# A change to a kernel

A Trainium2 kernel in raw Bass. Each change is traced through the code before it is run; then its result is given, and at the end why.

## The inputs

From the reference program:

~~~python
D_MODEL = 1024
BATCH = 1
SEQ = 2048
DEPTH = 2
DEC_BATCH = 1
DEC_SEQ = 32
PAST_LEN = 2048
CHUNK = 64
Q_BLOCK = 128
HEAD_DIM = 64
D_MIX = D_MODEL
A_WIDTH = D_MIX // 2
A_HEADS = A_WIDTH // HEAD_DIM
A_KV_HEADS = A_HEADS // 4
A_GROUP = A_HEADS // A_KV_HEADS
IDX_HEADS = A_HEADS
IDX_DIM = HEAD_DIM
IDX_W_SCALE = (IDX_HEADS * IDX_DIM) ** -0.5
TOPK_MAX = 256
B_WIDTH = D_MIX // 4
B_HEADS = B_WIDTH // HEAD_DIM
C_WIDTH = D_MIX // 4
C_HEADS = C_WIDTH // HEAD_DIM
ROPE_THETA = 10000.0
EPS = 1e-6
_SIZES = (A_WIDTH, A_KV_HEADS * HEAD_DIM, A_KV_HEADS * HEAD_DIM, A_WIDTH,
          IDX_HEADS * IDX_DIM, IDX_DIM, IDX_HEADS,
          B_WIDTH, B_WIDTH, B_WIDTH, B_WIDTH,
          C_WIDTH, C_WIDTH, C_WIDTH, C_WIDTH)
SPLIT_IDX = tuple(int(s) for s in np.cumsum(_SIZES)[:-1])
N_IN = int(sum(_SIZES))
kernel_name = 'hymba_dsa_hgrn2_retention_stream_step'
_drawn_inputs = setup_inputs
def setup_inputs(seed: int = 0) -> dict:
    key = jax.random.key(seed)
    ks = jax.random.split(key, 16)
    nrm = jax.random.normal
    f32 = jnp.float32
    return {
        'x_prompt': nrm(ks[0], (BATCH, SEQ, D_MODEL), f32),
        'x_sample': nrm(ks[1], (DEC_BATCH, DEC_SEQ, D_MODEL), f32),
        'cache_k': nrm(ks[2], (DEPTH, DEC_BATCH, PAST_LEN, A_KV_HEADS, HEAD_DIM), f32),
        'cache_v': nrm(ks[3], (DEPTH, DEC_BATCH, PAST_LEN, A_KV_HEADS, HEAD_DIM), f32),
        'cache_idx_k': nrm(ks[4], (DEPTH, DEC_BATCH, PAST_LEN, IDX_DIM), f32),
        'state_hgrn': 0.5 * nrm(ks[5], (DEPTH, DEC_BATCH, B_HEADS, HEAD_DIM, HEAD_DIM), f32),
        'state_ret': 4.0 * nrm(ks[6], (DEPTH, DEC_BATCH, C_HEADS, HEAD_DIM, HEAD_DIM), f32),
        'norm_g': 1.0 + 0.02 * nrm(ks[7], (DEPTH, D_MODEL), f32),
        'w_in': nrm(ks[8], (DEPTH, D_MODEL, N_IN), f32) * (D_MODEL ** -0.5),
        'q_norm_g': 1.0 + 0.02 * nrm(ks[9], (DEPTH, HEAD_DIM), f32),
        'k_norm_g': 1.0 + 0.02 * nrm(ks[10], (DEPTH, HEAD_DIM), f32),
        'hgrn_lb_logits': 0.5 * nrm(ks[11], (DEPTH, B_WIDTH), f32),
        'hgrn_norm_g': 1.0 + 0.02 * nrm(ks[12], (DEPTH, HEAD_DIM), f32),
        'ret_norm_g': 1.0 + 0.02 * nrm(ks[13], (DEPTH, HEAD_DIM), f32),
        'w_out': nrm(ks[14], (DEPTH, D_MIX, D_MODEL), f32) * (D_MIX ** -0.5),
    }
def setup_inputs(seed=0):
    import zlib
    import numpy as np
    out = dict(_drawn_inputs(seed))
    spreads = {}
    factors = {'q_norm_g': 27.395, 'hgrn_norm_g': 7.044, 'ret_norm_g': 6.365}
    for name, (base, spread) in spreads.items():
        noise = np.random.default_rng([zlib.crc32(name.encode()), seed]).standard_normal(out[name].shape)
        drawn = base * np.exp(spread * noise) if base else spread * noise
        out[name] = __import__('jax').numpy.asarray(drawn.astype(out[name].dtype))
    for name, factor in factors.items():
        out[name] = (out[name] * factor).astype(out[name].dtype)
    return out
~~~

## The kernel

This version passes the check below. Parts that the changes do not touch are left out, as marked.

~~~python
from contextlib import ExitStack
import numpy as np
import concourse.bass as bass
from concourse import mybir
F32 = mybir.dt.float32
BF16 = mybir.dt.bfloat16
I32 = mybir.dt.int32
ALU = mybir.AluOpType
ACT = mybir.ActivationFunctionType
AX_X = mybir.AxisListType.X
P = 128
HD = 64
# ... lines 13 to 18 left out
WIN = 32
# ... lines 20 to 22 left out
GROUPS = [("bqf", 512), ("big", 512), ("cqk", 512), ("cvg", 512), ("iq", 512), ("kvi", 328), ("aq", 512), ("ag", 512)]
GI = {n: i for i, (n, _) in enumerate(GROUPS)}
GOFF = {n: sum(w for _, w in GROUPS[:i]) for i, (n, _) in enumerate(GROUPS)}
N_IN = sum(w for _, w in GROUPS)
NG = len(GROUPS)
PJ_BANKS = 4
# ... lines 29 to 31 left out
class Steps:
    def __init__(self, eng, sem, base=0):
        self.eng, self.sem, self.base, self.n = eng, sem, base, 0
    def __call__(self, ins):
        self.n += 1
        ins.then_inc(self.sem, 1)
        self.eng.wait_ge(self.sem, self.base + self.n)
# ... lines 39 to 53 stand in the diff
        return nc.dram_tensor(name, shape, F32, kind="Internal").ap()
    kT_d, ikT_d = scratch("kT_d", [P, SEQ + TS]), scratch("ikT_d", [P, SEQ + TS])
    qT_d, iqT_d = scratch("qT_d", [NBLK, P, 4 * P]), scratch("iqT_d", [NBLK, P, 4 * P])
    iw_d, y_d = scratch("iw_d", [NBLK, P, 8]), scratch("y_d", [NBLK, P, D])
    def rows(b):
        return (b * P, P) if b < NB else (SEQ, TS)
    def recurrent_half(l, sem):
# ... lines 61 to 67 stand in the diff
            lrow = sb("lrow", [P, 2, P])
            ksc = sb("ksc", [P, 2, 4])
            gt = sb("gt", [P, 2, 2])
            bmask = sb("bmask", [P, P])
            ng = sb("ng", [P, DC])
            qg, kg = sb("qg", [P, HD]), sb("kg", [P, HD])
            hg, rg = sb("hg", [P, HD]), sb("rg", [P, HD])
            x = sb("x", [P, D])
            hT = sb("hT", [P, DC, P])
            bqf = sb("bqf", [P, 4, P])
            bi, egb, gb = sb("bi", [P, 256]), sb("egb", [P, 256]), sb("gb", [P, 256])
            cv, egc, gc = sb("cv", [P, 256]), sb("egc", [P, 256]), sb("gc", [P, 256])
# ... lines 80 to 102 left out
            sqa, junk = sb("sqa", [P, 512]), sb("junk", [P, D], BF16)
            def ps(name):
                return ctx.enter_context(nc.psum_tensor(name, [P, 512], F32))
            PJ = [ps(f"PJ{i}") for i in range(PJ_BANKS)]
            TR = [ps("TR0"), ps("TR1")]
            ATT, OU = ps("ATT"), ps("OU")
            trv = [t[:].rearrange("p (c t) -> p c t", c=4) for t in TR]
            consts, states_in, x_in = sem("consts"), sem("states_in"), sem("x_in")
            w_in_s = [sem(f"w_{n}") for n, _ in GROUPS]
# ... lines 112 to 135 left out
            def _(sp):
                def load_x(b):
                    r0, T = rows(b)
                    sp.dma_start(x[0:T, :], xs[l, r0:r0 + T, :]).then_inc(x_in, 16)
                load_x(0)
                for d, s in ((rope[:], c_rope[:, :, :]), (causal[:], c_causal[:, :]), (dmat[:], c_dmat[:, :, :]),
                             (lrow[:], c_lrow[:, :, :]), (ksc[:], c_ksc[:, :, :]), (gt[:], c_gt[:, :, :]),
                             (bmask[:], c_bmask[:, :]), (ng[:], norm_g[l, :, :]),
# ... lines 144 to 151 stand in the diff
                    o0 = r0 if b < NB else 0
                    if b == NB:
                        sp.wait_ge(sh_ok, 2 * NB)
                        for j in range(4):
                            sp.dma_start(hg_p[l, j, :, :], S2[64 * (j % 2):64 * (j % 2) + 64, j // 2, 64 * (j % 2):64 * (j % 2) + 64]).then_inc(st_st, 16)
                            sp.dma_start(rt_p[l, j, :, :], R2[64 * (j % 2):64 * (j % 2) + 64, j // 2, 64 * (j % 2):64 * (j % 2) + 64]).then_inc(st_st, 16)
# ... lines 158 to 161 left out
                    if b < NB:
# ... lines 163 to 195 left out
            def _(pe):
                mm = nc.tensor.matmul
                def transposes(dst, src, T):
                    for c, s in enumerate(src):
                        last = nc.tensor.transpose(dst[:, c, 0:T], s, ident[0:T, 0:T])
                    return last
                def x_transposes(t):
                    pe.wait_ge(h_ok, t + 1)
                    for half in range(2):
# ... lines 205 to 209 left out
                        for c in range(4):
                            k = 4 * half + c
                            last = nc.tensor.transpose(trv[bank][:, c, :], x[:, k * P:(k + 1) * P], ident[:])
                        last.then_inc(xT_ok, 1)
                def project(t, T, n):
                    g = GI[n]
                    wd = GROUPS[g][1]
                    if not isinstance(t, int) or t > 0 or g >= PJ_BANKS:
                        pn = GROUPS[(g - PJ_BANKS) % NG][0]
                        tt = t if g >= PJ_BANKS else t - 1
                        if pn in ACT_G:
                            pe.wait_ge(act_read, tt * len(ACT_G) + ACT_G[pn])
                        if pn in DVE_G:
# ... lines 223 to 230 stand in the diff
                    pe.wait_ge(hT_ok, 2 * t + 2)
                    project(t, T, "bqf")
                    project(t, T, "big")
                    pe.wait_ge(act_read, t * len(ACT_G) + ACT_G["bqf"])
                    wait(pe, hT_ok, 2 * t + 2)
# ... lines 236 to 244 left out
                    for p in range(2):
                        last = nc.tensor.transpose(TR[0][0:T, p * P:(p + 1) * P], k2T[:, p, 0:T], ident[:])
                    last.then_inc(k2t_ok, 1)
                    for h in (0, 2, 1, 3):
                        p, r = h // 2, slice(64 * (h % 2), 64 * (h % 2) + 64)
                        if h == 1:
                            last.then_inc(even_heads, 1)
                            pe.wait_ge(even_heads, 2 * t + 1)
                        for i in reversed(range(T // WIN)):
                            m = (WIN, 2 * WIN, P, P)[i]
                            q = qe if i == 0 else qw
                            last = mm(ATT[0:m, h * P + i * WIN:h * P + (i + 1) * WIN], kt[r, p, i, 0:m],
                                      q[r, p, i * WIN:(i + 1) * WIN], start=True, stop=True)
                    last.then_inc(atth_ok, 1)
# ... lines 259 to 262 left out
                    if isinstance(t, int) and t == NB:
# ... lines 264 to 268 left out
                    for h in (0, 2, 1, 3):
                        p, r = h // 2, slice(64 * (h % 2), 64 * (h % 2) + 64)
                        if h == 1:
                            last.then_inc(even_heads, 1)
                            pe.wait_ge(even_heads, 2 * t + 2)
                        last = mm(ATT[0:T, h * P:h * P + T], cqkT[r, 2 + p, 0:T], cqkT[r, p, 0:T], start=True, stop=True)
                    last.then_inc(attr_ok, 1)
# ... lines 276 to 280 left out
                    recurrence(T, cqs, R2, attr, cv, cks, or_ok)
                    project(t, T, "aq")
                    pe.wait_ge(ki_ok, t + 1)
                    for c, s in enumerate((ak, ik2)):
                        last = nc.tensor.transpose(trv[0][:, c, 0:T], s[0:T, :], ident[0:T, 0:T])
                    last.then_inc(kiT_ok, 1)
# ... lines 287 to 295 left out
                def recurrence(T, q, state, att, v, kend, done):
                    for p in range(2):
                        mm(OU[0:T, p * P:(p + 1) * P], q[:, p, 0:T], state[:, p, :], start=(p == 0), stop=False)
                    for h in range(4):
                        mm(OU[0:T, h * HD:(h + 1) * HD], att[0:T, h, 0:T], v[0:T, h * HD:(h + 1) * HD],
                           start=False, stop=(h == 3))
                    for p in range(2):
                        ke = kend[0:T, p, :] if len(kend.shape) == 3 else kend[0:T, p * P:(p + 1) * P]
                        last = mm(OU[:, 256 + p * P:256 + (p + 1) * P], ke, v[0:T, p * P:(p + 1) * P], start=True, stop=True)
                    last.then_inc(done, 1)
# ... lines 306 to 308 left out
                if NB > 1:
                    with pe.Fori(1, NB) as t:
                        block_of(t, P)
                block_of(NB, TS)
            @block.scalar
            def _(act):
                A = nc.scalar.activation
                def front(t, T):
                    act.wait_ge(x_in, 16 * t + 16)
                    A(junk[0:T, :], x[0:T, :], ACT.Square, accum_out=ssx[0:T, :]).then_inc(x_sq, 1)
                    act.wait_ge(x_rs, t + 1)
                    A(x[0:T, :], x[0:T, :], ACT.Copy, scale=rsx[0:T, 0:1]).then_inc(h_ok, 1)
                def read_proj(t, n):
                    act.wait_ge(proj, t * NG + GI[n] + 1)
                def block_of(t, T):
                    pj = {n: PJ[GI[n] % PJ_BANKS] for n in GI}
                    read_proj(t, "bqf")
                    wait(act, bqfT_ok, t)
                    A(bqf[0:T, :, :], pj["bqf"][0:T, :].rearrange("p (c n) -> p c n", c=4), ACT.Copy).then_inc(act_read, 1)
                    read_proj(t, "big")
                    wait(act, oh_ok, t)
                    A(bi[0:T, :], pj["big"][0:T, 0:256], ACT.Copy)
                    wait(act, yb_ok, 2 * t)
                    A(egb[0:T, :], pj["big"][0:T, 256:512], ACT.Exp, scale=-1.0).then_inc(act_read, 1)
                    act.wait_ge(bqfT_ok, t + 1)
                    A(ef[:, :, 0:T], trv[0][:, 2:4, 0:T], ACT.Exp, scale=-1.0).then_inc(ef_ok, 1)
                    A(bqT[:, :, 0:T], trv[0][:, 0:2, 0:T], ACT.Copy).then_inc(bq_copied, 1)
                    act.wait_ge(f_ok, t + 1)
                    A(fT[:, :, 0:T], fT[:, :, 0:T], ACT.Ln).then_inc(lf_ok, 1)
# ... lines 338 to 340 left out
                    A(qe[:, :, 0:T], bT[:, :, 0:T], ACT.Exp).then_inc(eb_ok, 1)
                    if T > WIN:
                        A(qw[:, :, WIN:T], bw[:, :, WIN:T], ACT.Exp).then_inc(eb_ok, 1)
                    else:
                        A(qw[:, :, 0:T], bT[:, :, 0:T], ACT.Exp).then_inc(eb_ok, 1)
                    for p in range(2):
                        A(k2T[:, p, 0:T], bT[:, p, 0:T], ACT.Exp, scale=-1.0, bias=bT[:, p, T - 1:T])
                        for i in range(T // WIN):
                            ref = 0.0 if i == 0 else bT[:, p, i * WIN - 1:i * WIN]
                            A(kt[:, p, i, 0:(i + 1) * WIN], bT[:, p, 0:(i + 1) * WIN], ACT.Exp, scale=-1.0, bias=ref)
                    A(elast[:], bT[:, :, T - 1], ACT.Exp).then_inc(kt_ok, 1)
                    read_proj(t, "cvg")
                    wait(act, or_ok, t)
                    A(cv[0:T, :], pj["cvg"][0:T, 0:256], ACT.Copy)
                    wait(act, yb_ok, 2 * t)
                    A(egc[0:T, :], pj["cvg"][0:T, 256:512], ACT.Exp, scale=-1.0).then_inc(act_read, 1)
                    act.wait_ge(cqkT_ok, t + 1)
                    wait(act, attr_ok, t)
                    A(cqkT[:, :, 0:T], trv[1][:, :, 0:T], ACT.Copy).then_inc(cqkT_c, 1)
                    act.wait_ge(k2t_ok, t + 1)
                    A(k2[0:T, :, :], TR[0][0:T, 0:256].rearrange("p (c n) -> p c n", c=2), ACT.Copy).then_inc(k2_ok, 1)
                    act.wait_ge(oh_ok, t + 1)
                    wait(act, msoh, 2 * t)
                    A(sqo[0:T, :], OU[0:T, 0:256], ACT.Square).then_inc(sqo_ok, 1)
# ... lines 365 to 367 left out
                    A(av[0:T, :], kvi[0:T, 128:256], ACT.Copy)
                    A(iw[0:T, :], kvi[0:T, 320:328], ACT.Copy, scale=IDX_W_SCALE).then_inc(av_ok, 1)
                    wait(act, msk, t)
                    A(sqk[0:T, :], kvi[0:T, 0:128], ACT.Square).then_inc(sqk_ok, 1)
                    act.wait_ge(iqT_ok, t + 1)
                    wait(act, st_iq, 16 * t)
                    A(iqT[:, :, 0:T], trv[1][:, :, 0:T], ACT.Copy).then_inc(iqT_c, 1)
                    act.wait_ge(or_ok, t + 1)
                    act.wait_ge(msoh, 2 * t + 1)
                    A(sqo[0:T, :], OU[0:T, 0:256], ACT.Square).then_inc(sqo_ok, 1)
# ... lines 378 to 380 left out
                    A(sqa[0:T, :], pj["aq"][0:T, :], ACT.Square).then_inc(act_read, 1)
# ... lines 382 to 385 left out
                    A(kiT[:, :, 0:T], trv[0][:, 0:2, 0:T], ACT.Copy).then_inc(kiT_c, 1)
                    read_proj(t, "ag")
                    wait(act, dve_read, t * len(DVE_G))
                    A(ega[0:T, :], pj["ag"][0:T, :], ACT.Exp, scale=-1.0).then_inc(act_read, 1)
                    act.wait_ge(aqT_ok, t + 1)
                    wait(act, st_q, 16 * t)
                    A(qT[:, :, 0:T], trv[1][:, :, 0:T], ACT.Copy).then_inc(aqT_c, 1)
# ... lines 393 to 397 left out
                if NB > 1:
                    with act.Fori(1, NB) as t:
                        block_of(t, P)
                block_of(NB, TS)
            @block.gpsimd
            def _(pool):
                def rsqrt(src_ok, done, out, in_, value):
                    pool.wait_ge(src_ok, value)
                    nc.gpsimd.tensor_tensor(out, in_, mhalf[0:in_.shape[0], 0:in_.shape[1]], ALU.pow).then_inc(done, 1)
# ... lines 407 to 416 left out
                if NB > 1:
                    with pool.Fori(1, NB) as t:
                        block_of(t, P)
                block_of(NB, TS)
            @block.vector
            def _(dve):
                V = nc.vector
                def bc(ap, shape, axis):
                    return ap.unsqueeze(axis).broadcast_to(shape)
# ... lines 426 to 428 left out
                def rotate(step, t, T, src, dst, nh, read=(), done=()):
# ... lines 430 to 432 left out
                    d4 = dst.rearrange("p (h g d) -> p h g d", g=2, d=HALF)
# ... lines 434 to 454 left out
                def block_of(t, T):
                    base = t * DVE_STEPS if isinstance(t, int) else dve.snap(t * DVE_STEPS)
                    n = [0]
                    def step(ins, done=None, value=None):
                        if done is not None:
                            ins.then_inc(done, 1)
# ... lines 461 to 463 left out
                        ins.then_inc(dve_step, 1)
# ... lines 465 to 469 left out
                    pj = {g: PJ[GI[g] % PJ_BANKS] for g in GI}
# ... lines 471 to 487 left out
                    step(V.tensor_tensor(gb3, gb3, bc(hg[0:T, :], h3, 1), ALU.mult))
# ... lines 489 to 518 left out
                    step(V.tensor_tensor(gc3, gc3, bc(rg[0:T, :], h3, 1), ALU.mult))
# ... lines 520 to 523 left out
                    for i in range(nw):
                        m = (i + 1) * WIN
                        tw = slice(i * WIN, m)
# ... lines 527 to 556 left out
                    step(V.tensor_tensor(k3, k3, bc(kg[0:T, :], [T, 2, HD], 1), ALU.mult))
# ... lines 558 to 566 left out
                    step(V.tensor_tensor(a3, a3, bc(qg[0:T, :], [T, 8, HD], 1), ALU.mult))
# ... lines 568 to 579 left out
                def x_mean_square(t):
                    dve.wait_ge(x_sq, t + 1)
                    V.tensor_scalar(ssx[:], ssx[:], 1.0 / D, EPS, ALU.mult, ALU.add).then_inc(x_ms, 1)
                def x_to_hT(t):
                    for half in range(2):
                        dve.wait_ge(xT_ok, 2 * t + half + 1)
                        V.tensor_tensor(hT[:, 4 * half:4 * half + 4, :], trv[1 - half],
                                        ng[:, 4 * half:4 * half + 4].unsqueeze(2).broadcast_to([P, 4, P]),
# ... lines 588 to 601 left out
                if NB > 1:
                    with dve.Fori(1, NB) as t:
                        block_of(t, P)
                block_of(NB, TS)
    def attention_half(l, sem):
        with ExitStack() as ctx:
            def sb(name, shape, dt=F32):
                return ctx.enter_context(nc.sbuf_tensor(name, shape, dt))
            wo = sb("w_out_sb", [P, DC, D])
            kT = [sb("kT_p", [P, SEQ]), sb("kT_s", [P, PAST + TS])]
# ... lines 612 to 618 stand in the diff
            WMAX = max(SEQ, PAST + TS)
            sc = [sb("sc0", [P, WMAX]), sb("sc1", [P, WMAX])]
            rl = sb("rl", [P, 4, 512])
            mneg = [sb("mneg0", [P, WMAX], BF16), sb("mneg1", [P, WMAX], BF16)]
            glo, ghi = sb("glo", [P, WMAX], BF16), sb("ghi", [P, WMAX], BF16)
            junk = sb("junkb", [P, 512], BF16)
            iqT, iw = sb("iqTb", [P, 2, 4 * P]), sb("iwb", [P, 2, 8])
            qT, qTb = sb("qTf", [P, 2, 4 * P]), sb("qTh", [P, 2, 4 * P], BF16)
            yt, xr = sb("yt", [P, 2, D]), sb("xr", [P, 2, D])
            pt = sb("pt", [P, 4, 512])
            oT = sb("oT", [P, 2, 512])
            yT = sb("yTb", [P, DC, P])
            on, rs = sb("on", [P, 512]), sb("rs", [P, 8])
            mxt, mx = sb("mxt", [P, 8, 5]), sb("mx", [P, 8])
            md = sb("md", [P, 8, P], BF16)
            small = {n: sb(n, [P, 1]) for n in "vmax vmin rng mid cnt dlt lo hi chi need".split()}
            stp = sb("stp", [P, NIT + 1])
# ... lines 636 to 642 stand in the diff
            def keys_of(b):
                return (0, (b + 1) * P, K_P) if b < NB else (1, PAST + TS, K_S)
            def searched(b):
                _, W, K = keys_of(b)
                return W > K
            def tiles(W):
                return [(c, min(512, W - c)) for c in range(0, W, 512)]
            def key_blocks(W):
                return [(c, min(P, W - c)) for c in range(0, W, P)]
            def before(b, f):
                return sum(f(i) for i in range(b))
            def n_idx(b):
                return 8 * len(tiles(keys_of(b)[1])) if searched(b) else 0
            def n_qk(b):
                return 8 * len(tiles(keys_of(b)[1]))
            def n_main(b):
                return 2 * len(key_blocks(keys_of(b)[1]))
            block = ctx.enter_context(nc.Block())
            @block.sync
            def _(sp):
                def go(d, src, name):
                    sp.dma_start(d, src).then_inc(s[name], 16)
                def load_idx(b):
                    r0, T = rows(b)
                    if b >= 2:
                        sp.wait_ge(s["idx_ok"], before(b - 1, n_idx))
                        sp.wait_ge(s["acc_ok"], before(b - 1, n_idx))
                    go(iqT[:, b % 2, 0:4 * T], iqT_d[b, :, 0:4 * T], f"b_iq{b % 2}")
                    go(iw[0:T, b % 2, :], iw_d[b, 0:T, :], f"b_iq{b % 2}")
                def load_q(b):
                    r0, T = rows(b)
                    if b >= 2:
                        sp.wait_ge(s["qkt_ok"], before(b - 1, n_main))
                        sp.wait_ge(s["qb_ok"], b - 1)
                        sp.wait_ge(s["yX_ok"], b - 1)
                    go(qT[:, b % 2, 0:4 * T], qT_d[b, :, 0:4 * T], f"b_q{b % 2}")
                    go(yt[0:T, b % 2, :], y_d[b, 0:T, :], f"b_y{b % 2}")
                    if b >= 2:
                        sp.wait_ge(s[f"b_st{b % 2}"], 16 * (b // 2))
                    go(xr[0:T, b % 2, :], xs[l, r0:r0 + T, :], f"b_x{b % 2}")
                load_idx(0)
                load_q(0)
                go(kT[0][:], kT_d[:, 0:SEQ], "b_kp")
                go(ikT[0][:], ikT_d[:, 0:SEQ], "b_kp")
                for h in range(2):
                    go(va[0][:, :, h, 0:HD], v_p[l, :, h * HD:(h + 1) * HD].rearrange("(b p) d -> p b d", p=P), "b_vp")
# ... lines 689 to 704 stand in the diff
                        load_idx(b + 2)
                    if b >= 1:
                        q0, Tq = rows(b - 1)
                        sp.wait_ge(s["res_ok"], 2 * b)
                        go(xs[l + 1, q0:q0 + Tq, :], xr[0:Tq, (b - 1) % 2, :], f"b_st{(b - 1) % 2}")
# ... lines 710 to 712 left out
                go(xs[l + 1, r0:r0 + T, :], xr[0:T, (NBLK - 1) % 2, :], f"b_st{(NBLK - 1) % 2}")
                sp.wait_ge(s["b_st0"], 16 * ((NBLK + 1) // 2))
                sp.wait_ge(s["b_st1"], 16 * (NBLK // 2))
            @block.tensor
            def _(pe):
                mm = nc.tensor.matmul
                uses = [[], []]
                def bank(half, reader):
                    n = len(uses[half])
                    if n >= 2:
# ... lines 723 to 741 stand in the diff
                                r = slice(64 * half, 64 * half + 64)
                                n += 1
                                ps = bank(half, (s["max_ok"], n))
                                mm(ps[0:T, 0:wd], qTb[r, b % 2, p * T:(p + 1) * T], kTb[c][r, c0:c0 + wd],
                                   start=True, stop=True).then_inc(s["qk_ok"], 1)
                def indexer(b):
                    c, W, _ = keys_of(b)
                    T = rows(b)[1]
                    if not searched(b):
# ... lines 751 to 756 stand in the diff
                                r = slice(64 * half, 64 * half + 64)
                                n += 1
                                ps = bank(half, (s["relu_ok"], n))
                                mm(ps[0:T, 0:wd], iqT[r, b % 2, p * T:(p + 1) * T], ikT[c][r, c0:c0 + wd],
                                   start=True, stop=True).then_inc(s["idx_ok"], 1)
                def attention(b):
                    c, W, _ = keys_of(b)
# ... lines 764 to 768 left out
                    if b == 0:
                        pe.wait_ge(s["b_vp"], 32)
                    if b == NB:
                        pe.wait_ge(s["b_vs"], 64)
                    base = before(b, n_main)
                    steps = [(k0, kw, kv) for k0, kw in key_blocks(W) for kv in range(2)]
                    def logits(i):
                        k0, kw, kv = steps[i]
                        r = slice(64 * kv, 64 * kv + 64)
                        ps = bank(kv, (s["exp_ok"], base + i + 1))
                        mm(ps[0:kw, 0:4 * T], kT[c][r, k0:k0 + kw], qT[r, b % 2, 0:4 * T], start=True, stop=False)
                        mm(ps[0:kw, 0:4 * T], mneg[b % 2][0:T, k0:k0 + kw], identb[0:T, :, 0:T], start=False, stop=False)
                        mm(ps[0:kw, 0:4 * T], onesb[0:T, 0:kw], md[0:T, 4 * kv:4 * kv + 4, 0:T],
                           start=False, stop=True).then_inc(s["qkt_ok"], 1)
                    def values(i):
                        k0, kw, kv = steps[i]
                        pe.wait_ge(s["exp_ok"], base + i + 1)
                        mm(PV[kv][:, 0:4 * T], va[c][0:kw, k0 // P, kv, :], pt[0:kw, (base + i) % 4, 0:4 * T],
# ... lines 787 to 794 left out
                def out_transposes(b):
# ... lines 796 to 799 left out
                    for kv in range(2):
                        for p in range(4):
                            last = nc.tensor.transpose(X[kv][0:T, p * P:(p + 1) * P], oT[:, kv, p * T:(p + 1) * T], ident[:])
                        last.then_inc(s["oX_ok"], 1)
                def mixed_transposes(b):
                    T = rows(b)[1]
                    pe.wait_ge(s["on_ok"], b + 1)
                    for c in range(DC):
                        last = nc.tensor.transpose(X[c // 4][:, (c % 4) * P:(c % 4) * P + T], yt[0:T, b % 2, c * P:(c + 1) * P],
                                                   ident[0:T, 0:T])
                    last.then_inc(s["yX_ok"], 1)
                def project(b):
                    T = rows(b)[1]
                    pe.wait_ge(s["yT_ok"], b + 1)
                    if b == 0:
                        pe.wait_ge(s["b_wo"], 16)
                    for n in range(2):
                        for c in range(DC):
                            last = mm(X[n][0:T, :], yT[:, c, 0:T], wo[:, c, n * 512:(n + 1) * 512],
# ... lines 819 to 828 stand in the diff
                    if b >= 1:
                        out_transposes(b - 1)
                    if b + 1 < NBLK:
                        indexer(b + 1)
                    if b >= 1:
                        mixed_transposes(b - 1)
                        project(b - 1)
                    attention(b)
                out_transposes(NBLK - 1)
                mixed_transposes(NBLK - 1)
                project(NBLK - 1)
# ... lines 840 to 851 stand in the diff
                    T = rows(b)[1]
                    n = before(b, n_idx)
                    for c0, wd in tiles(keys_of(b)[1]):
                        for p in range(4):
                            for half in range(2):
# ... lines 857 to 860 left out
                                A(rl[0:T, (n - 1) % 4, 0:wd], sc_bank(half)[0:T, 0:wd], ACT.Relu).then_inc(s["relu_ok"], 1)
# ... lines 862 to 868 left out
                def exponentials(b):
                    c, W, _ = keys_of(b)
                    T = rows(b)[1]
                    n = before(b, n_main)
                    for k0, kw in key_blocks(W):
                        for kv in range(2):
# ... lines 875 to 878 left out
                            A(pt[0:kw, (n - 1) % 4, 0:4 * T], sc_bank(kv)[0:kw, 0:4 * T], ACT.Exp,
# ... lines 880 to 882 left out
                    for kv in range(2):
                        act.wait_ge(s["pv_ok"], n - 1 + kv)
                        A(oT[:, kv, 0:4 * T], PV[kv][:, 0:4 * T], ACT.Copy).then_inc(s["oT_ok"], 1)
                def mixed_copies(b):
                    T = rows(b)[1]
                    act.wait_ge(s["yX_ok"], b + 1)
                    if b >= 1:
# ... lines 890 to 896 stand in the diff
                    if b + 1 < NBLK:
                        indexer(b + 1)
                    if b >= 1:
                        mixed_copies(b - 1)
                    exponentials(b)
                mixed_copies(NBLK - 1)
            @block.gpsimd
            def _(pool):
                G = nc.gpsimd
                G.memset(va[0][:, :, :, HD:P], 1.0)
                G.memset(va[1][:, :, :, HD:P], 1.0)
                G.memset(onesb[:], 1.0)
                for i in range(4):
                    last = G.tensor_copy(identb[:, i, :], ident[:])
                last.then_inc(s["b_prep"], 1)
                pool.wait_ge(s["b_prep"], 1)
                def q_copy(b):
# ... lines 914 to 917 left out
                    G.tensor_copy(qTb[:, b % 2, 0:4 * T], qT[:, b % 2, 0:4 * T]).then_inc(s["qb_ok"], 1)
                def max_diagonals(b):
                    T = rows(b)[1]
                    pool.wait_ge(s["mx_ok"], b + 1)
                    if b >= 1:
                        pool.wait_ge(s["qkt_ok"], before(b, n_main))
# ... lines 924 to 934 stand in the diff
                    if b + 2 < NBLK:
                        q_copy(b + 2)
            @block.vector
            def _(dve):
                V = nc.vector
# ... lines 940 to 944 left out
                def maxima(b):
                    c, W, _ = keys_of(b)
# ... lines 947 to 949 left out
                    for j, (c0, wd) in enumerate(tiles(W)):
                        for p in range(4):
                            for half in range(2):
# ... lines 953 to 957 left out
                                V.tensor_tensor_reduce(out=junk[0:T, 0:wd], in0=sc_bank(half)[0:T, 0:wd],
                                                       in1=mneg[b % 2][0:T, c0:c0 + wd], scale=1.0, scalar=-3e38,
# ... lines 960 to 966 left out
                def normalise(b):
# ... lines 968 to 970 left out
                    for kv in range(2):
                        x3 = X[kv][0:T, :].rearrange("p (h d) -> p h d", h=4)
# ... lines 973 to 977 left out
                def accumulate(b):
                    if not searched(b):
                        return
                    T = rows(b)[1]
                    n = before(b, n_idx)
                    for half in range(2):
                        count[half] += n_idx(b) // 2
                    dst = sc[b % 2]
                    dve.wait_ge(s[f"b_iq{b % 2}"], 32 * (b // 2 + 1))
                    for c0, wd in tiles(keys_of(b)[1]):
                        for p in range(4):
                            for half in range(2):
                                n += 1
                                h = 4 * half + p
                                dve.wait_ge(s["relu_ok"], n)
                                src, w1 = rl[0:T, (n - 1) % 4, 0:wd], iw[0:T, b % 2, h:h + 1]
                                o = dst[0:T, c0:c0 + wd]
                                if p == 0 and half == 0:
                                    V.tensor_scalar(o, src, w1, None, ALU.mult).then_inc(s["acc_ok"], 1)
# ... lines 997 to 1001 left out
                def add_residual(b):
                    T = rows(b)[1]
                    dve.wait_ge(s[f"b_x{b % 2}"], 16 * (b // 2 + 1))
                    for n in range(2):
                        dve.wait_ge(s["op_ok"], 2 * b + n + 1)
                        o = xr[0:T, b % 2, n * 512:(n + 1) * 512]
                        V.tensor_tensor(o, o, X[n][0:T, :], ALU.add).then_inc(s["res_ok"], 1)
                def select(b):
# ... lines 1010 to 1014 left out
                    if not searched(b):
# ... lines 1016 to 1029 left out
                    if b < NB:
# ... lines 1031 to 1051 left out
                dve.wait_ge(s["b_const"], 16)
# ... lines 1053 to 1067 left out
    with ExitStack() as whole:
        def sem(name):
            return whole.enter_context(nc.semaphore(name))
        ident = whole.enter_context(nc.sbuf_tensor("ident", [P, P], F32))
        oml = whole.enter_context(nc.sbuf_tensor("oml", [P, DEPTH, 2], F32))
        lbt = whole.enter_context(nc.sbuf_tensor("lbt", [P, DEPTH, 2], F32))
        copied, lb_in, lb_step, lb_exp = sem("copied"), sem("lb_in"), sem("lb_step"), sem("lb_exp")
        with ExitStack() as ctx:
            lg = ctx.enter_context(nc.sbuf_tensor("lg", [P, DEPTH, 2], F32))
# ... lines 1077 to 1079 left out
            def _(sp):
                sp.dma_start(lg[:], lb_logits[:, :, :]).then_inc(lb_in, 16)
                sp.dma_start(ident[:], c_ident[:, :]).then_inc(lb_in, 16)
# ... lines 1083 to 1086 left out
            def _(act):
# ... lines 1088 to 1090 left out
            def _(dve):
# ... lines 1092 to 1094 left out
                for l in range(1, DEPTH):
                    step(nc.vector.tensor_tensor(mx[:], mx[:], lg[:, l, :], ALU.max))
                for l in range(DEPTH):
# ... lines 1098 to 1101 left out
                for l in range(1, DEPTH):
                    step(nc.vector.tensor_tensor(mx[:], mx[:], lg[:, l, :], ALU.add))
                step(nc.vector.reciprocal(mx[:], mx[:]))
                for l in range(DEPTH):
                    step(nc.vector.tensor_tensor(lg[:, l, :], lg[:, l, :], mx[:], ALU.mult))
                for l in range(1, DEPTH):
# ... lines 1108 to 1114 left out
        with nc.Fori(0, DEPTH) as l:
            recurrent_half(l, layer_sem)
            attention_half(l, layer_sem)
            with nc.Block() as block:
                @block.gpsimd
                def _(pool):
# ... lines 1121 to 1123 left out
def shape_constants(seq, past, ts):
    nb = seq // P
    half = HD // 2
    pos = np.zeros((nb + 1, P), np.float32)
    pos[:nb] = np.arange(seq, dtype=np.float32).reshape(nb, P)
    pos[nb, :ts] = past + np.arange(ts)
    freq = (10000.0 ** (-np.arange(half, dtype=np.float64) / half)).astype(np.float32)
    ang = (pos[:, :, None] * freq).astype(np.float32).astype(np.float64)
    rope = np.concatenate([np.cos(ang), np.sin(ang)], -1).astype(np.float32).transpose(1, 0, 2)
    lg = np.log(1.0 - np.exp(np.linspace(np.log(1.0 / 32), np.log(1.0 / 512), 4)))
    n = np.arange(P)
    diff = n[None, :] - n[:, None]
    dmat = np.where(diff[:, None, :] >= 0, np.exp(np.maximum(diff, 0)[:, None, :] * lg[None, :, None]), 0.0) * HD ** -0.5
    lrow = np.zeros((P, 2, P))
    ksc = np.zeros((P, 2, 4))
    gt = np.zeros((P, 2, 2))
    for p in range(2):
        for j in range(2):
            r = slice(64 * j, 64 * j + 64)
            lrow[r, p, :] = np.exp((n + 1.0) * lg[2 * p + j])
            for v, T in enumerate((P, ts)):
                gt[r, v, p] = np.exp(T * lg[2 * p + j])
    for v, T in enumerate((P, ts)):
        ksc[:T, v, :] = np.exp((T - 1.0 - n[:T])[:, None] * lg[None, :]) * HD ** -0.5
    bmask = np.kron(np.eye(2), np.ones((64, 64)))
    causal = (diff >= 0)
    return [np.ascontiguousarray(a.astype(np.float32)) for a in
            (rope, np.eye(P), causal, dmat, lrow, ksc, gt, bmask,
             np.broadcast_to(2.0 ** -np.arange(NIT + 1), (P, NIT + 1)))]
def column_order():
    sizes = [("aq", 512), ("ak", 128), ("av", 128), ("ag", 512), ("iq", 512), ("ik", 64), ("iw", 8), ("bq", 256),
             ("bf", 256), ("bi", 256), ("bg", 256), ("cq", 256), ("ck", 256), ("cv", 256), ("cg", 256)]
    at, cols = 0, {}
    for n, wd in sizes:
        cols[n] = np.arange(at, at + wd)
        at += wd
    pairs = [h for p in range(4) for h in (p, p + 4)]
    for n in ("aq", "iq"):
        cols[n] = cols[n].reshape(8, HD)[pairs].ravel()
    parts = {"bqf": "bq bf", "big": "bi bg", "cqk": "cq ck", "cvg": "cv cg", "iq": "iq", "kvi": "ak av ik iw",
             "aq": "aq", "ag": "ag"}
    return np.concatenate([cols[c] for n, _ in GROUPS for c in parts[n].split()])
def kernel(x_prompt, x_sample, cache_k, cache_v, cache_idx_k, state_hgrn, state_ret, norm_g, w_in, q_norm_g,
           k_norm_g, hgrn_lb_logits, hgrn_norm_g, ret_norm_g, w_out):
    import concourse.bacc as _bacc
    from concourse.bass_utils import run_bass_kernel_spmd as _run
    arr = [np.asarray(a) for a in (x_prompt, x_sample, cache_k, cache_v, cache_idx_k, state_hgrn, state_ret, norm_g,
                                   w_in, q_norm_g, k_norm_g, hgrn_lb_logits, hgrn_norm_g, ret_norm_g, w_out)]
    xp, xsm, ck, cv, ci, sh, sr, ng, wi, qg, kg, lb, hg, rg, wo = arr
    depth, d = ng.shape
# ... lines 1174 to 1183 stand in the diff
    nc = _bacc.Bacc("TRN2", target_bir_lowering=False, num_devices=1)
    arrays, args = {}, []
    for i, a in enumerate(ins):
        a = np.ascontiguousarray(a)
        arrays[f"in_{i}"] = a
        args.append(nc.dram_tensor(f"in_{i}", a.shape, mybir.dt.from_np(a.dtype), kind="ExternalInput").ap())
    for i, shape in enumerate(outs):
        args.append(nc.dram_tensor(f"out_{i}", shape, F32, kind="ExternalOutput").ap())
# ... lines 1192 to 1194 left out
    y = x[depth]
    return (y[None, :seq], y[None, seq:], k.reshape(depth, 1, seq, 2, HD), v.reshape(depth, 1, seq, 2, HD),
            ik.reshape(depth, 1, seq, HD), h[:, None], rt[:, None], ks.reshape(depth, 1, ts, 2, HD),
            vs.reshape(depth, 1, ts, 2, HD), iks.reshape(depth, 1, ts, HD), hs[:, None], rs[:, None])
~~~

## The check

Each version is built for the chip and then run in the instruction-level simulator with its race detector on. The run must end, and the outputs must be finite and agree with the reference within bounds. A version can fail by a data race, a semaphore race, a deadlock, NaN or inf, wrong values, a read of memory that it has not written, or a refusal by the build. The simulator fills memory that was never written with NaN and refuses most reads of bytes that still belong to an earlier tile. The race detector takes semaphore waits and drains, with what follows from them, as order. Queue order serves between TensorE's matmuls and transposes, except in the row-tile case below; on another engine it does not order a compute instruction's write after an earlier compute instruction's read, whatever the distance. It also counts as data races, when nothing orders them, two engines on one PSUM bank and 32-partition quadrant, reads included; two matmuls from different row tiles of one tiling mode into one bank and quadrant; and two Pool instructions in which different Q7 cores both read or both write the same 16 partitions, the cores being counted from each operand's start partition. A wait on an engine's compute instruction covers its earlier compute instructions. Most reads of SBUF or PSUM bytes last written under another tensor's name are refused, padding included.

## Change 1, to the kernel above

~~~diff
--- before.py
+++ after.py
@@ -39,15 +39,13 @@
 def build(nc, xin, cache_k, cache_v, cache_i, st_h, st_r, norm_g, w_in, q_g, k_g, lb_logits, h_g, r_g, w_out,
           c_rope, c_ident, c_causal, c_dmat, c_lrow, c_ksc, c_gt, c_bmask, c_pow,
           xs, k_p, v_p, ik_p, hg_p, rt_p, k_s, v_s, ik_s, hg_s, rt_s):
-    DEPTH, D, _ = w_in.shape
+    DEPTH, D = w_in.shape[0], w_out.shape[3]
     DC = D // P
     SEQ = k_p.shape[1]
     TS = k_s.shape[1]
-    PAST = cache_k.shape[1]
+    PAST = cache_k.shape[2]
     NB = SEQ // P
     NPB = PAST // P
-    KEYS = max(SEQ, PAST + TS)
-    NKB = NB + 1 if SEQ >= PAST + TS else NPB + 1
     K_P, K_S = min(256, SEQ // 4), min(256, (PAST + TS) // 4)
     NBLK = NB + 1
     def scratch(name, shape):
@@ -61,7 +59,7 @@
         with ExitStack() as ctx:
             def sb(name, shape, dt=F32):
                 return ctx.enter_context(nc.sbuf_tensor(name, shape, dt))
-            w = sb("w_in_sb", [P, DC, N_IN])
+            w = sb("w_in_sb", [P, DC * N_IN])
             rope = sb("rope", [P, NBLK, HD])
             causal = sb("causal", [P, P])
             dmat = sb("dmat", [P, 4, P])
@@ -144,8 +142,8 @@
                              (qg[:], q_g[l, :, :]), (kg[:], k_g[l, :, :]), (hg[:], h_g[l, :, :]), (rg[:], r_g[l, :, :])):
                     sp.dma_start(d, s).then_inc(consts, 16)
                 for g, (n, wd) in enumerate(GROUPS):
-                    sp.dma_start(w[:, :, GOFF[n]:GOFF[n] + wd], w_in[l, :, GOFF[n]:GOFF[n] + wd]
-                                 .rearrange("(c p) n -> p c n", p=P)).then_inc(w_in_s[g], 16)
+                    cols = slice(DC * GOFF[n], DC * (GOFF[n] + wd))
+                    sp.dma_start(w[:, cols], w_in[l, :, cols]).then_inc(w_in_s[g], 16)
                 for b in range(NBLK):
                     r0, T = rows(b)
                     dst_k, dst_v, dst_i = (k_p, v_p, ik_p) if b < NB else (k_s, v_s, ik_s)
@@ -223,8 +221,9 @@
                             pe.wait_ge(dve_read, tt * len(DVE_G) + DVE_G[pn])
                     if isinstance(t, int) and t == 0:
                         pe.wait_ge(w_in_s[g], 16)
+                    wg = w[:, DC * GOFF[n]:DC * (GOFF[n] + wd)].rearrange("p (c n) -> p c n", c=DC)
                     for c in range(DC):
-                        last = mm(PJ[g % PJ_BANKS][0:T, 0:wd], hT[:, c, 0:T], w[:, c, GOFF[n]:GOFF[n] + wd],
+                        last = mm(PJ[g % PJ_BANKS][0:T, 0:wd], hT[:, c, 0:T], wg[:, c, :],
                                   start=(c == 0), stop=(c == DC - 1))
                     last.then_inc(proj, 1)
                 def block_of(t, T):
@@ -612,7 +611,6 @@
             kTb = [sb("kTb_p", [P, SEQ], BF16), sb("kTb_s", [P, PAST + TS], BF16)]
             ikT = [sb("ikT_p", [P, SEQ]), sb("ikT_s", [P, PAST + TS])]
             va = [sb("va_p", [P, NB, 2, P]), sb("va_s", [P, NPB + 1, 2, P])]
-            stage = sb("stage", [P, NPB, P])
             identb = sb("identb", [P, 4, P], BF16)
             onesb = sb("onesb", [P, P], BF16)
             pw = sb("pw", [P, NIT + 1])
@@ -636,7 +634,7 @@
             SC = [[ctx.enter_context(nc.psum_tensor(f"SC{h}{i}", [P, 512], F32)) for i in range(2)] for h in range(2)]
             PV = [ctx.enter_context(nc.psum_tensor(f"PV{i}", [P, 512], F32)) for i in range(2)]
             X = [ctx.enter_context(nc.psum_tensor(f"X{i}", [P, 512], F32)) for i in range(2)]
-            names = ("b_wo b_kp b_ks b_stage b_vp b_vs b_const b_prep ctr ctr_c b_iq0 b_iq1 b_q0 b_q1 b_y0 b_y1 b_x0 b_x1 b_st0 b_st1 "
+            names = ("b_wo b_kp b_ks b_vp b_vs b_const b_prep kb_ok b_iq0 b_iq1 b_q0 b_q1 b_y0 b_y1 b_x0 b_x1 b_st0 b_st1 "
                      "idx_ok relu_ok acc_ok qk_ok max_ok qkt_ok exp_ok pv_ok oT_ok oX_ok on_ok yX_ok yT_ok op_ok "
                      "res_ok md_ok mx_ok mneg_ok qb_ok b_step x_read")
             s = {n: sem(n) for n in names.split()}
@@ -689,16 +687,15 @@
                 go(pw[:], c_pow[:, :], "b_const")
                 load_idx(1)
                 load_q(1)
-                go(wo[:], w_out[l, :, :].rearrange("(c p) n -> p c n", p=P), "b_wo")
+                go(wo[:], w_out[l, :, :, :], "b_wo")
                 go(kT[1][:, PAST:PAST + TS], kT_d[:, SEQ:SEQ + TS], "b_ks")
                 go(ikT[1][:, PAST:PAST + TS], ikT_d[:, SEQ:SEQ + TS], "b_ks")
                 for h in range(2):
-                    go(va[1][:, 0:NPB, h, 0:HD], cache_v[l, :, h * HD:(h + 1) * HD].rearrange("(b p) d -> p b d", p=P), "b_vs")
+                    go(va[1][:, 0:NPB, h, 0:HD], cache_v[l, :, :, h * HD:(h + 1) * HD], "b_vs")
                     go(va[1][0:TS, NPB, h, 0:HD], v_s[l, :, h * HD:(h + 1) * HD], "b_vs")
-                go(stage[:], cache_k[l, :, :].rearrange("(b p) d -> p b d", p=P), "b_stage")
-                sp.wait_ge(s["ctr"], NPB)
+                go(kT[1][:, 0:PAST], cache_k[l, :, :], "b_ks")
                 for h in range(2):
-                    go(stage[:, :, h * HD:(h + 1) * HD], cache_i[l, :, :].rearrange("(b p) d -> p b d", p=P), "b_stage")
+                    go(ikT[1][h * HD:(h + 1) * HD, 0:PAST], cache_i[l, :, :], "b_ks")
                 for b in range(NBLK):
                     r0, T = rows(b)
                     if b + 2 < NBLK:
@@ -723,19 +720,13 @@
                         pe.wait_ge(*uses[half][n - 2])
                     uses[half].append(reader)
                     return SC[half][n % 2]
-                def cache_transposes():
-                    for which in range(2):
-                        pe.wait_ge(s["b_stage"], 16 if which == 0 else 48)
-                        for i in range(NPB):
-                            n = which * NPB + i
-                            if n >= 2:
-                                pe.wait_ge(s["ctr_c"], n - 1)
-                            nc.tensor.transpose(X[n % 2][:, 0:P], stage[:, i, :], ident[:]).then_inc(s["ctr"], 1)
                 def logit_maxima(b):
                     c, W, _ = keys_of(b)
                     T = rows(b)[1]
                     n = before(b, n_qk)
                     pe.wait_ge(s["qb_ok"], b + 1)
+                    if b in (0, NB):
+                        pe.wait_ge(s["kb_ok"], 1 if b == 0 else 2)
                     for c0, wd in tiles(W):
                         for p in range(4):
                             for half in range(2):
@@ -751,6 +742,8 @@
                         return
                     n = before(b, n_idx)
                     pe.wait_ge(s[f"b_iq{b % 2}"], 32 * (b // 2 + 1))
+                    if b == NB:
+                        pe.wait_ge(s["b_ks"], 80)
                     for c0, wd in tiles(W):
                         for p in range(4):
                             for half in range(2):
@@ -819,10 +812,7 @@
                                       start=(c == 0), stop=(c == DC - 1))
                         last.then_inc(s["op_ok"], 1)
                 pe.wait_ge(s["b_prep"], 1)
-                cache_transposes()
-                pe.wait_ge(s["ctr_c"], 2 * NPB)
                 pe.wait_ge(s["b_kp"], 32)
-                pe.wait_ge(s["b_ks"], 32)
                 indexer(0)
                 for b in range(NBLK):
                     logit_maxima(b)
@@ -840,12 +830,6 @@
             @block.scalar
             def _(act):
                 A = nc.scalar.activation
-                def cache_copies():
-                    for n in range(2 * NPB):
-                        dst = (kT if n < NPB else ikT)[1]
-                        i = n % NPB
-                        act.wait_ge(s["ctr"], n + 1)
-                        A(dst[:, i * P:(i + 1) * P], X[n % 2][:, 0:P], ACT.Copy).then_inc(s["ctr_c"], 1)
                 def indexer(b):
                     if not searched(b):
                         return
@@ -890,7 +874,6 @@
                         act.wait_ge(s["op_ok"], 2 * b)
                     A(yT[:, 0:4, 0:T], X[0][:].rearrange("p (c t) -> p c t", c=4)[:, :, 0:T], ACT.Copy)
                     A(yT[:, 4:8, 0:T], X[1][:].rearrange("p (c t) -> p c t", c=4)[:, :, 0:T], ACT.Copy).then_inc(s["yT_ok"], 1)
-                cache_copies()
                 indexer(0)
                 for b in range(NBLK):
                     skip_maxima(b)
@@ -924,11 +907,10 @@
                     G.tensor_tensor(md[0:T, :, 0:T], identb[0:T, 0, 0:T].unsqueeze(1).broadcast_to([T, 8, T]),
                                     mx[0:T, :].unsqueeze(2).broadcast_to([T, 8, T]), ALU.mult).then_inc(s["md_ok"], 1)
                 pool.wait_ge(s["b_kp"], 32)
-                G.tensor_copy(kTb[0][:], kT[0][:])
+                G.tensor_copy(kTb[0][:], kT[0][:]).then_inc(s["kb_ok"], 1)
                 q_copy(0)
-                pool.wait_ge(s["ctr_c"], NPB)
-                pool.wait_ge(s["b_ks"], 32)
-                G.tensor_copy(kTb[1][:], kT[1][:])
+                pool.wait_ge(s["b_ks"], 80)
+                G.tensor_copy(kTb[1][:], kT[1][:]).then_inc(s["kb_ok"], 1)
                 q_copy(1)
                 for b in range(NBLK):
                     max_diagonals(b)
@@ -1174,10 +1156,13 @@
     seq, ts, past = xp.shape[1], xsm.shape[1], ck.shape[2]
     def over_partitions(g):
         return np.broadcast_to(g[:, None, :], (depth, P, g.shape[1]))
-    ins = [np.concatenate([xp[0], xsm[0]], 0), ck.reshape(depth, past, 2 * HD), cv.reshape(depth, past, 2 * HD),
-           ci.reshape(depth, past, HD), sh[:, 0], sr[:, 0], ng.reshape(depth, d // P, P).transpose(0, 2, 1),
-           wi[:, :, column_order()], over_partitions(qg), over_partitions(kg), lb.reshape(depth, 2, P).transpose(2, 0, 1), over_partitions(hg),
-           over_partitions(rg), wo] + shape_constants(seq, past, ts)
+    wi = wi[:, :, column_order()].reshape(depth, d // P, P, N_IN).transpose(0, 2, 1, 3)
+    w_cols = np.concatenate([wi[..., GOFF[n]:GOFF[n] + wd].reshape(depth, P, -1) for n, wd in GROUPS], -1)
+    ins = [np.concatenate([xp[0], xsm[0]], 0), ck.reshape(depth, past, 2 * HD).transpose(0, 2, 1),
+           cv.reshape(depth, past // P, P, 2 * HD).transpose(0, 2, 1, 3), ci[:, 0].transpose(0, 2, 1), sh[:, 0], sr[:, 0], ng.reshape(depth, d // P, P).transpose(0, 2, 1),
+           w_cols, over_partitions(qg), over_partitions(kg), lb.reshape(depth, 2, P).transpose(2, 0, 1), over_partitions(hg),
+           over_partitions(rg),
+           wo.reshape(depth, d // P, P, d).transpose(0, 2, 1, 3)] + shape_constants(seq, past, ts)
     outs = [(depth + 1, seq + ts, d), (depth, seq, 128), (depth, seq, 128), (depth, seq, HD), (depth, 4, HD, HD),
             (depth, 4, HD, HD), (depth, ts, 128), (depth, ts, 128), (depth, ts, HD), (depth, 4, HD, HD),
             (depth, 4, HD, HD)]
~~~

### Trace

1. The diff, in order.
 - Head of `build`: `D = w_out.shape[3]`, `PAST = cache_k.shape[2]`; `KEYS` and `NKB` removed.
 - `w` becomes `[P, DC * N_IN]`; one 2-D DMA per group on `w_in_s[g]`.
 - `project`: operand `wg[:, c, :]`.
 - `stage` removed; semaphores `b_stage ctr ctr_c` removed, `kb_ok` added.
 - SP: `wo` and `va[1]` loaded from new layouts; `kT[1]` and both halves of `ikT[1]` loaded directly on `b_ks`.
 - PE: `cache_transposes` and its waits removed, `b_ks` 32 at the start removed; `kb_ok` wait in `logit_maxima` for b in (0, NB); `b_ks` 80 in `indexer(NB)`.
 - ACT: `cache_copies` removed.
 - Pool: `kb_ok` increments, `b_ks` 80 in place of `ctr_c` and `b_ks` 32.
 - Host: new layouts of w_in, w_out and the caches.

2. Shapes. `wo.reshape(depth, 8, 128, 1024).transpose(0, 2, 1, 3)` is (2, 128, 8, 1024), so `w_out.shape[3]` = 1024 and DC = 8. `cache_k` is (2, 2048, 128) transposed to (2, 128, 2048), so `cache_k.shape[2]` = 2048 and NPB = 16. `w_in.shape[0]` = 2. `SEQ` and `TS` come from `k_p` and `k_s`, unchanged. `KEYS` and `NKB` appear in no printed line; the left-out lines cannot be checked. `WMAX` computes its own maximum.

3. Does the weight layout agree on host and chip? N_IN = 7*512 + 328 = 3912. The host reshapes row index to (c, p), transposes to (depth, p, c, n), then for each group flattens (c, n) to 8*wd columns and concatenates in `GROUPS` order. Group g therefore starts at 8*GOFF: bqf 0, big 4096, cqk 8192, kvi 8*2560 = 20480 with length 2624, aq 23104, ag 27200, end 31296 = 8*3912. The SP slice `slice(DC * GOFF[n], DC * (GOFF[n] + wd))` names the same columns on both sides. `wg` splits them as "(c n)" with c=8, so `wg[:, c, :]` is rows c*128..c*128+127 of the group, against `hT[:, c, ...]`, which holds x columns c*128 onward. It is a unit-step run of wd floats, at most 512, legal as the moving operand. The kvi output `0:328` matches.

4. Who orders the weight reads? One DMA per group still gives 16 on `w_in_s[g]`, and `pe.wait_ge(w_in_s[g], 16)` in the t == 0 trip precedes the first matmul. Later trips follow on the same queue. The tensor `w` keeps its size, so the first half's addresses do not move.

5. `wo`: source `w_out[l, :, :, :]` is [128, 8, 1024], element (p, c, n) = row c*128+p, as the old rearrange gave. Its only visible reader waits `b_wo` 16. Unchanged count.

6. `va[1]`: host `cv.reshape(depth, 16, 128, 128).transpose(0, 2, 1, 3)` is (p, b, d). The slice for h is [128, 16, 64] into `va[1][:, 0:16, h, 0:64]`. Two DMAs per h, four in all, 64, equal to `pe.wait_ge(s["b_vs"], 64)`. The Pool memset writes columns 64..127, disjoint from these.

7. `kT[1]`: partitions must be kv*64+d. The old path transposed `stage[:, i, :]`, whose column is kv*64+d; the new DRAM tensor has that as its row. Columns 0..2047 come from the cache and 2048..2079 from `kT_d`. For `ikT[1]`, `ci[:, 0].transpose(0, 2, 1)` is (2, 64, 2048), copied to partitions 0..63 and 64..127, as the old stage had two copies side by side. Every byte of both tensors is written under its own name before a full-width copy.

8. Count of `b_ks`: kT tail 16, ikT tail 16, cache_k 16, cache_i 32: total 80. Could 80 be met early by partial completions? The Trainium skill, in "DMA: Bandwidth & Descriptors", warns that in-flight DMAs sharing a semaphore can fill an intermediate count. Here 80 is the whole total, so it can be reached only when all five have landed. No printed wait asks for 32 or 48 of `b_ks` any more.

9. Readers of `kT[1]`. Pool: `pool.wait_ge(s["b_ks"], 80)` then `G.tensor_copy(kTb[1][:], kT[1][:])`. PE in `attention(NB)` reads `kT[1]` in fp32 with no `b_ks` wait in the printed lines. Is it covered? The main loop runs `logit_maxima(NB)` before `attention(NB)`; that waits `kb_ok` 2, which the Pool raises on the copy issued after its own `b_ks` 80. The order follows through the Pool.

10. Readers of `ikT[1]`. `indexer(NB)` is called in trip b = NB-1 = 15, before `logit_maxima(NB)`, so step 9 does not help it. `searched(16)`: 2080 > 256, so it does not return early, and `if b == NB: pe.wait_ge(s["b_ks"], 80)` precedes the matmuls. Closed. `indexer(2..15)` reads `ikT[0]`, behind `b_kp` 32.

11. Readers of `kTb`. Trip 0: `kb_ok` 1. Trips 1..15 read `kTb[0]` already ordered. Trip 16: `kb_ok` 2. The first copy reads `kT[0]` after `b_kp` 32. Can a wait for `kb_ok` 1 be met by the wrong increment? Both are on the Pool, with the second behind the first in the same queue and behind `q_copy(0)`. The PE's preceding `qb_ok` 1 wait also covers the first copy, since a wait on an engine's compute instruction covers its earlier compute instructions.

12. Deadlock? SP issues all five `b_ks` DMAs before its block loop. Before them stand `load_idx(0)`, `load_idx(1)`, `load_q(0)`, `load_q(1)`, whose waits apply only for b >= 2. The removed `sp.wait_ge(s["ctr"], NPB)` leaves nothing to block. Pool waits `b_ks` 80 before `q_copy(1)`; PE needs `qb_ok` 2 only in trip 1. No cycle.

13. Waits lost with the removed blocks. PE lost `b_stage`, `ctr_c` 32 and `b_ks` 32. The `ctr_c` wait protected X against ACT copies, which are gone; X is first written by `out_transposes(0)`, and `normalise` reads `X[kv][0:T, :]`, all 512 columns of which the transposes write. `b_prep` 1 remains for `identb` and `onesb`. ACT lost its `ctr` waits; its next call `indexer(0)` returns, as W=128 is not above 256, or goes on with `idx_ok`-style waits partly left out. ACT no longer writes `kT[1]` or `ikT[1]`.

14. Does the early DMA into `kT[1]` hit live bytes? It starts inside the new block, like the `stage` and `kT[0]` loads before it. The end waits of the first half lie in left-out lines; `stage` was equally written by an unguarded DMA, and the printed stores of this half end with `b_st0` and `b_st1` waits.

15. Semaphore clearing across layers sits in left-out lines 1121 to 1123; `kb_ok` is made by the same `sem(n)` comprehension as its neighbours. SBUF use falls by 8 KiB per partition.

16. Weighing: no fault is found. The riskiest new access is the PE's fp32 read of `kT[1]` in `attention(NB)`, closed by `pe.wait_ge(s["kb_ok"], 1 if b == 0 else 2)` behind the Pool's `b_ks` 80; for `ikT[1]` it is `pe.wait_ge(s["b_ks"], 80)`. The forecast is a pass, with the remaining doubt in left-out lines.

Verdict before the run: it passes the check (chance of passing: 91 in 100).

### Result

The version failed with a data race.

~~~text
RaceCondition: Single-core race (core 0)
WRITE(iqTb) without proper synchronization with prior op WRITE(iqTb) that updates b_iq0 to 16, but this WRITE only waited on b_iq0 >= 0. Both are SDMA packets (numbered per (queue, engine) ring, over the whole run, in the order their producers registered them): prior is packets on HWDGE queue of SP (qSPDynamicHW) engines 0,1,2,3,4,5,6,7,8,9,10,11,12,13,14,15 (#251 on engine 0); current is packets on HWDGE queue of SP (qSPDynamicHW) engines 0,1,2,3,4,5,6,7,8,9,10,11,12,13,14,15 (#276 on engine 0): same ring (engine 0), but no packet from #251 up to (not including) #276 carries DMB or WB, and a  [cut]
Prior Instruction I-2399 :  SP DMACopy out=[dt.float32@iqTb_set:[[1024, 128], [1, 512]]] in=[dt.float32@iqT_d_set:[[512, 128], [1, 512]]] queue=qSPDynamicHW mode=Copy oob_is_err=True cce_op=AluOpType.bypass single_packet=False ant_dge_precooked=True  update:S[b_iq0]+=16
Current Instruction I-2458 :  SP DMACopy wait:S[acc_ok]>=0 out=[dt.float32@iqTb_set:[[1024, 128], [1, 512]]] in=[dt.float32@iqT_d_set+131072:[[512, 128], [1, 512]]] queue=qSPDynamicHW mode=Copy oob_is_err=True cce_op=AluOpType.bypass single_packet=False ant_dge_precooked=True  update:S[b_iq0]+=16
~~~

## Trying a fix

The prior write is `load_idx(0)` into slot 0 of `iqT`, which raises `b_iq0`; the current one is `load_idx(2)`, source offset 131072 = 2 * 128 * 512, with nothing counted on `b_iq0`. The message is cut after "and a". K_P is 256, so blocks 0 and 1 (W = 128, 256) are unsearched and `before(1, n_idx)` is 0: the `idx_ok` and `acc_ok` waits hold at once. The removed `sp.wait_ge(s["ctr"], NPB)` had ordered this through the PE's `b_stage` 16, raised behind the first load on the same rings. A repair must await the slot's previous pair, 32 per use. `load_idx(3)` has the same hole, `before(2, n_idx)` being 0, so the wait belongs inside `load_idx`, where it covers `iw` too.

~~~diff
--- before.py
+++ after.py
@@ -664,4 +664,5 @@
                     r0, T = rows(b)
                     if b >= 2:
+                        sp.wait_ge(s[f"b_iq{b % 2}"], 32 * (b // 2))
                         sp.wait_ge(s["idx_ok"], before(b - 1, n_idx))
                         sp.wait_ge(s["acc_ok"], before(b - 1, n_idx))
~~~

For block 2 the wait is `b_iq0` 32, the whole total of the two loads of block 0; for block 3 it is `b_iq1` 32. Later blocks ask for 32 per earlier use, all issued by the SP before, so no wait can block and no count changes. `load_q(2)` already has nonzero `qkt_ok`, `qb_ok` and `yX_ok` waits. What remains is a second race hidden by this one, perhaps resting on left-out lines. Chance of passing: 88 in 100.

The patched version passed the check.

The run confirms that the race is gone and shows no second one; the patched version was not run on a chip. It cures the fault and keeps the whole change. "A repair must await" is too strong: `accumulate` and both `indexer` functions return early for blocks 0 and 1, so `load_idx` could skip them, with `b_iq` counts lowered. "no wait can block" holds for deadlock only: the SP can stall until the pair lands.

## Why change 1 failed

The rule that decides the case is in the Trainium skill's page on DMA: a wait for the full count of a DMA's completion semaphore orders a later DMA behind it, and a shared queue or engine does not. Before the change that order came by accident, since a semaphore increment lands only after every earlier write from its SDMA engine.

On a chip stale block 0 data could land last. Many packets lie between; whether it happens was not run.

The trace in hindsight. Step 12 stopped short: its deadlock finding holds, but its question was too narrow. It said that the removed `sp.wait_ge(s["ctr"], NPB)` "leaves nothing to block" and never asked what that wait had ordered. Step 13 listed the lost waits of PE and ACT and omitted SP's. Evaluating the thresholds in the first loop trip would have shown the hole that the patched version closes.

Step 13 had the needed fact, "W=128 is not above 256", yet hedged with "or goes on"; with `K_P` = 256, `indexer(0)` simply returns. Step 14 leaned on `stage` having been "equally written by an unguarded DMA", which shows nothing about `kT[1]`, whose cache columns were formerly written by ACT after `ctr`. Step 8's count of 80 for `b_ks` holds. Step 16 found no fault and left the remaining doubt to left-out lines, while `load_idx`, `n_idx`, `searched` and the removed wait all stand in printed lines.

To carry over. When a change removes a wait from a queue that issues DMAs, evaluate the threshold of every later wait guarding a reused slot; where meeting it does not imply that the first load has landed, as with a threshold of 0 because no one consumed that load, find what else orders the two writes.
